# A change to a kernel

A Trainium2 kernel in Tile. Each change is traced through the code before it is run; then its result is given, and at the end why.

## The inputs

From the reference program:

~~~python
D_MODEL = 2048
BATCH = 1
SEQ = 256
DEPTH = 1
CHUNK = 64
PLE_DIM = 256
MIX_WIDTH = D_MODEL
SSM_WIDTH = MIX_WIDTH // 2
SSM_GROUP = 16
SSM_GROUPS = SSM_WIDTH // SSM_GROUP
SSM_STATE = 64
SB_WIDTH = MIX_WIDTH - SSM_WIDTH
SB_HEAD_DIM = 128
SB_HEADS = SB_WIDTH // SB_HEAD_DIM
Q_BLOCK = 128
D_FF = ((8 * D_MODEL // 3 + 255) // 256) * 256
EPS = 1e-6
DT_MIN = 1e-3
DT_MAX = 1e-1
LAMBDA_RE_MAX = -1e-4
kernel_name = "hybrid_s5_stickbreaking_macaron_layer"
_drawn_inputs = setup_inputs
def setup_inputs(seed: int = 0) -> dict:
    key = jax.random.key(seed)
    ks = iter(jax.random.split(key, 40))
    D, F = D_MODEL, D_FF
    G, H, P = SSM_GROUPS, SSM_GROUP, SSM_STATE
    def nrm(shape, scale):
        return scale * jax.random.normal(next(ks), shape, jnp.float32)
    def gain(n):
        return 1.0 + nrm((DEPTH, n), 0.02)
    n_idx = jnp.arange(P, dtype=jnp.float32)
    return {
        "x": nrm((BATCH, SEQ, D), 1.0),
        "p": nrm((DEPTH, BATCH, SEQ, PLE_DIM), 1.0),
        "ffn1_norm": gain(D),
        "ffn1_w_gate": nrm((DEPTH, D, F), D ** -0.5),
        "ffn1_w_up": nrm((DEPTH, D, F), D ** -0.5),
        "ffn1_w_down": nrm((DEPTH, F, D), F ** -0.5),
        "mix_norm": gain(D),
        "w_in": nrm((DEPTH, D, SSM_WIDTH + 3 * SB_WIDTH), D ** -0.5),
        "ssm_lambda_re": -0.5 + nrm((DEPTH, G, P), 0.01),
        "ssm_lambda_im": math.pi * jnp.broadcast_to(n_idx, (DEPTH, G, P)) + nrm((DEPTH, G, P), 0.01),
        "ssm_b_re": nrm((DEPTH, G, P, H), (2 * H) ** -0.5),
        "ssm_b_im": nrm((DEPTH, G, P, H), (2 * H) ** -0.5),
        "ssm_c_re": nrm((DEPTH, G, H, P), (2 * P) ** -0.5),
        "ssm_c_im": nrm((DEPTH, G, H, P), (2 * P) ** -0.5),
        "ssm_log_dt": jax.random.uniform(next(ks), (DEPTH, G), jnp.float32, math.log(DT_MIN), math.log(DT_MAX)),
        "ssm_d": nrm((DEPTH, SSM_WIDTH), 1.0),
        "ssm_w_glu": nrm((DEPTH, SSM_WIDTH, SSM_WIDTH), SSM_WIDTH ** -0.5),
        "ssm_b_glu": nrm((DEPTH, SSM_WIDTH), 0.01),
        "q_norm": gain(SB_HEAD_DIM),
        "k_norm": gain(SB_HEAD_DIM),
        "out_norm_ssm": gain(SSM_WIDTH),
        "out_norm_sb": gain(SB_WIDTH),
        "w_out": nrm((DEPTH, MIX_WIDTH, D), MIX_WIDTH ** -0.5),
        "ffn2_norm": gain(D),
        "ffn2_w_gate": nrm((DEPTH, D, F), D ** -0.5),
        "ffn2_w_up": nrm((DEPTH, D, F), D ** -0.5),
        "ffn2_w_down": nrm((DEPTH, F, D), F ** -0.5),
        "ple_norm": gain(D),
        "w_ple_gate": nrm((DEPTH, D, D), D ** -0.5),
        "w_ple_proj": nrm((DEPTH, PLE_DIM, D), PLE_DIM ** -0.5),
        "ple_post_norm": gain(D),
    }
def setup_inputs(seed=0):
    import zlib
    import numpy as np
    out = dict(_drawn_inputs(seed))
    spreads = {}
    factors = {'ffn1_norm': 7.188,
     'mix_norm': 4.053,
     'ssm_lambda_re': 200.0,
     'ssm_b_re': 3.282,
     'ssm_b_im': 3.354,
     'ssm_c_re': 3.289,
     'ssm_c_im': 3.296,
     'ssm_b_glu': 64.0,
     'q_norm': 8.0,
     'k_norm': 8.0,
     'out_norm_ssm': 58.72,
     'out_norm_sb': 51.536,
     'ffn2_norm': 24.95,
     'ple_norm': 64.0,
     'ple_post_norm': 200.0}
    for name, (base, spread) in spreads.items():
        noise = np.random.default_rng([zlib.crc32(name.encode()), seed]).standard_normal(out[name].shape)
        drawn = base * np.exp(spread * noise) if base else spread * noise
        out[name] = jnp.asarray(drawn.astype(out[name].dtype))
    for name, factor in factors.items():
        out[name] = (out[name] * factor).astype(out[name].dtype)
    return out
~~~

## The kernel

This version passes the check below. Parts that the changes do not touch are left out, as marked.

~~~python
import math
from contextlib import ExitStack, contextmanager
import concourse.bass as bass
import concourse.tile as tile
from concourse import mybir
from concourse._compat import with_exitstack
from concourse.masks import make_identity
F32 = mybir.dt.float32
F32R = mybir.dt.float32r
I32 = mybir.dt.int32
AF = mybir.ActivationFunctionType
ALU = mybir.AluOpType
AX = mybir.AxisListType
# ... lines 14 to 23 left out
NB = 512
# ... lines 25 to 28 left out
def layer_kernel(ctx: ExitStack, tc: tile.TileContext, a: dict, shapes: dict, out: bass.AP):
    nc = tc.nc
    _, T, D = shapes["x"]
# ... lines 32 to 38 left out
    TT = T // P
    ND = D // NB
    KD = D // P
    NF = F // NB
    NR = NG // 2
    NC = T // SL
    assert TT == 2 and NP == 64 and HC == 16 and DH == P and NC == 64 and SW == NH * DH
    cpool = ctx.enter_context(tc.tile_pool(name="const", bufs=1))
    smp = ctx.enter_context(tc.tile_pool(name="small", bufs=9))
    wp = ctx.enter_context(tc.tile_pool(name="wts", bufs=4))
    actp = ctx.enter_context(tc.tile_pool(name="act", bufs=1))
    comp = ctx.enter_context(tc.tile_pool(name="com", bufs=1))
# ... lines 51 to 57 left out
    def get(pool, tag, width=1024, bufs=1):
        return pool.tile([P, width], F32, tag=tag, name=uid(tag), bufs=bufs)
    def com(tag):
        return get(comp, tag, *{"sg": (1024, 1), "h": (1024, 2), "sq": (NB, 1), "mid": (2048, 1)}[tag])
# ... lines 62 to 67 left out
    def small(n=8):
        return smp.tile([P, 8], F32, tag="sm", name=uid("sm"))[:, :n]
# ... lines 70 to 78 left out
    def step():
        for g in list(beside):
            if next(g, beside) is beside:
# ... lines 82 to 85 left out
    def put_off(steps, fn, *args):
        def g():
            for _ in range(steps):
                yield
            fn(*args)
        return start(g())
    def pin(ins):
        return tc.keep_in_program_order(ins)
# ... lines 94 to 98 left out
    def make_masks():
        u = com("h")[:, :P]
# ... lines 101 to 106 left out
    def place_x():
        for t in range(TT):
            x = wp.tile([P, ND, NB], F32, tag="raw", name=uid("x"), bufs=5)
            xt[t][:] = [x[:, n, :] for n in range(ND)]
    def fetch_x(rows):
        place_x()
        for n in range(ND):
# ... lines 114 to 116 left out
    scr_x = dramp.tile([T, D], F32, name="scr_x")
# ... lines 118 to 120 left out
    def load_turned(n):
        turned = com("h" if n != 2 else "sg")
# ... lines 123 to 126 left out
    widths = [KD] * 4 + [NH] * 4 + [1] * 2
# ... lines 128 to 133 left out
    def split(hi, lo, src, scale=None, pinned=False):
        if scale is None:
# ... lines 136 to 142 left out
    def split_each(hi, lo, src, scales):
        for j, scale in enumerate(scales):
            nc.scalar.activation(hi[:, j], src[:, j], AF.Copy, scale=scale)
        for j, scale in enumerate(scales):
# ... lines 147 to 150 left out
    def rsqrt_mean(ss, n, width):
        ms = small(width)
        nc.vector.tensor_scalar(ms, ss, 1.0 / n, EPS, op0=ALU.mult, op1=ALU.add)
        r = small(width)
        nc.scalar.activation(r, ms, AF.Sqrt)
        nc.vector.reciprocal(r, r)
        t = small(width)
        nc.vector.tensor_tensor(out=t, in0=r, in1=r, op=ALU.mult)
        nc.vector.tensor_tensor(out=t, in0=t, in1=ms, op=ALU.mult)
        nc.vector.tensor_scalar(t, t, -0.5, 1.5, op0=ALU.mult, op1=ALU.add)
        nc.vector.tensor_tensor(out=r, in0=r, in1=t, op=ALU.mult)
        return r
# ... lines 163 to 184 left out
        ps = aux()
        for _ in range(n):
            pin(nc.tensor.matmul(ps[:, :P], lhsT=ones, rhs=ones, start=True, stop=True))
    def first_quarters(w, xn):
        rest = com("h")
        raws = [wp.tile([P, 4, NB], F32, tag="raw", name=uid("raw"), bufs=5) for _ in range(2)]
# ... lines 191 to 198 left out
        part = halves("n")
        parts = [[wp.tile([P, 2, NB], F32R, tag=s, name=uid(s)) for s in ("whi", "wlo")] for _ in range(2)]
        for j in range(4):
            xj = rest[:, (j - 1) * T : j * T] if j else gains[:, NCOL:]
            xhi, xlo = (u[:, j, :] for u in part)
# ... lines 204 to 214 left out
        xn.parts[0] = part
# ... lines 216 to 218 left out
    def weight_pair():
# ... lines 220 to 222 left out
        return [
            pool.tile([P, 2, NB], F32R, tag=s, name=uid(s), bufs=3 if pool is extra else None) for s in tags
# ... lines 225 to 230 left out
    def weight_split(raw, nk, own=None):
        for h in range(nk // 2):
            if own:
                hi, lo = (own.tile([P, 2, NB], F32R, name=uid(s)) for s in ("whi", "wlo"))
# ... lines 235 to 238 left out
    def weight_halves(w, k0, nk, n0, own=None):
        raw = wp.tile([P, 4, NB], F32, tag="raw", name=uid("raw"), bufs=5)
        src = w[k0 * P : (k0 + nk) * P, n0 : n0 + NB].rearrange("(j p) n -> p j n", p=P)
        nc.sync.dma_start(raw[:, :nk, :], src)
        return weight_split(raw, nk, own)
    def gemm_half(ps, half, ts, start, stop, cols=slice(0, NB)):
        (ahi, alo), (h, hi, lo) = half
        for j in range(2):
            for t in ts:
                lh = ahi[:, 2 * h + j, t * P : (t + 1) * P]
                ll = alo[:, 2 * h + j, t * P : (t + 1) * P]
                nc.tensor.matmul(ps[t], lhsT=lh, rhs=hi[:, j, cols], start=start and j == 0, stop=False)
                nc.tensor.matmul(ps[t], lhsT=ll, rhs=hi[:, j, cols], start=False, stop=False)
        for j in range(2):
            for t in ts:
                lh = ahi[:, 2 * h + j, t * P : (t + 1) * P]
                nc.tensor.matmul(ps[t], lhsT=lh, rhs=lo[:, j, cols], start=False, stop=stop and j == 1)
    def gemm_block(act, w, n0, nkt, first=()):
        ps = [acc(), acc()]
        for k0 in range(0, nkt, 4):
            part = act(k0 // 4)
            quarter = first[k0 // 4] if k0 // 4 < len(first) else weight_halves(w, k0, min(4, nkt - k0), n0)
            for half in list(quarter):
                k = k0 + 2 * half[0]
                gemm_half(ps, (part, half), range(TT), k == 0, k + 2 == nkt)
                if first and half[0] == 0 and k0 + 4 < nkt:
                    act(k0 // 4 + 1)
                step()
        return ps
    def gemm_pair(act, ws, nkt):
        ps = [[acc(), acc()] for _ in ws]
        last = nkt // 4 - 1
        for ks in (range(last - 1), (last - 1,), (last,)):
            for (w, n0), banks in zip(ws, ps):
                for k in ks:
                    part = act(k)
                    for half in list(weight_halves(w, 4 * k, 4, n0)):
                        gemm_half(banks, (part, half), range(TT), k + half[0] == 0, k == last and half[0] == 1)
                        step()
                if last in ks:
                    yield banks
    def gemm_resident(act, w, n0, nkt, own, own_k, parts=1):
        halves = []
        for k0 in range(0, nkt, 4):
            part = act(k0 // 4)
            for half in weight_halves(w, k0, min(4, nkt - k0), n0, own=own if k0 < own_k else None):
                halves.append((part, half))
        for t in range(TT):
            n = parts if t == TT - 1 else 1
            for c in range(n):
                ps = acc()[:, : NB // n]
                for i, half in enumerate(halves):
                    gemm_half({t: ps}, half, (t,), i == 0, i == len(halves) - 1, slice(c * NB // n, (c + 1) * NB // n))
                yield ps
    class Normed:
        def __init__(self, gain, laid=None, kinds="nnnn", late=1):
            self.early = ND - late
# ... lines 296 to 300 left out
            self.ss = [small(ND) for _ in range(TT)]
            self.r = None
        def block(self, n):
            if self.laid:
                ps = self.laid(n)
            elif n < self.early:
                if n % 2 == 0 or self.mid is None:
                    self.mid = com("mid")
# ... lines 309 to 311 left out
                out = com("h")
                for t in range(TT):
                    turn_blocks(mid, xt[t][n], t, 0, 4)
                soon = n >= ND - 2
# ... lines 316 to 334 left out
        def squares(self, n):
            for t in range(TT):
                pin(nc.scalar.activation(com("sq"), xt[t][n], AF.Square, accum_out=self.ss[t][:, n : n + 1]))
            if n == ND - 1:
                s = small(TT)
                for t in range(TT):
                    nc.vector.tensor_reduce(out=s[:, t : t + 1], in_=self.ss[t], axis=AX.X, op=ALU.add)
                self.r = rsqrt_mean(s, D, TT)
# ... lines 343 to 348 left out
    def whole_rows(pool, parts, pinned=False):
        hi, lo = parts
        u = pool.tile([P, 2, NB], F32, tag="sum", name=uid("whole"), bufs=2)
        added = nc.vector.tensor_tensor(
            out=u.rearrange("p j n -> p (j n)"), in0=hi.bitcast(F32).rearrange("p j t -> p (j t)"),
            in1=lo.bitcast(F32).rearrange("p j t -> p (j t)"), op=ALU.add,
        )
        if pinned:
            pin(added)
        return u.rearrange("p j n -> p (j n)").rearrange("p (j x b) -> p j x b", j=4, b=32)
    def sum_forms(pool, u, kind="n"):
        sums = pool.tile([P, 2, NB], F32, tag="sum", name=uid("rows"), bufs=2)
        s = sums.rearrange("p j n -> p (j n)").rearrange("p (z j x b) -> p z j x b", z=4, j=2, b=32)
        (a11, a21), (a12, a22) = ([u[:, k : k + 2, 4 * t : 4 * t + 4] for t in range(TT)] for k in (0, 2))
        for z, (x, y, op) in enumerate((
            (a21, a22, ALU.subtract), (s[:, 0], a11, ALU.subtract),
            (a11, a21, ALU.subtract), (a12, s[:, 1], ALU.add),
        )):
            nc.vector.tensor_tensor(out=s[:, z], in0=x, in1=y, op=op)
        both = halves(kind)
        split(*both, sums.rearrange("p j n -> p (j n)").rearrange("p (z t) -> p z t", z=4))
        return both
    class Seven:
        def __init__(self, act, sums, ws, pool, turns):
            self.act, self.sums, self.ws, self.pool, self.turns = act, sums, ws, pool, turns
            self.banks = {}
            self.begun = set()
        def bank(self, z):
            if z not in self.banks:
                if z in (1, 2, 4, 5):
                    self.banks[z] = acc()
                else:
                    double = aux()
                    for i, zz in enumerate((6, 7) if z in (6, 7) else (3, 8)):
                        self.banks[zz] = double[:, i * NB : (i + 1) * NB]
                    self.banks[6.7 if z in (6, 7) else 3.8] = double
            return self.banks[z]
        def begin(self, z):
            fresh = z not in self.begun
            self.begun.add(z)
            return fresh
        def product(self, z, left, src, final):
            self.multiply(z, left, self.prepare(src), final)
        def prepare(self, src):
            hi, lo = weight_pair()
            self.last = split(hi, lo, src)
            return hi, lo
        def multiply(self, z, left, parts, final):
            hi, lo = parts
            ps = self.bank(z)
            begin = self.begin(z)
            lh, ll = left
            for j in range(2):
                nc.tensor.matmul(ps, lhsT=lh[j], rhs=hi[:, j], start=begin and j == 0, stop=False)
# ... lines 403 to 406 left out
            t = self.pool.tile([P, 2, NB], F32, tag="sum", name=uid("sum"), bufs=2)
            nc.vector.tensor_tensor(out=t, in0=x, in1=y, op=ALU.add)
            return t
        def load(self, kb):
            raws = []
            for w, n0 in self.ws:
                raw = wp.tile([P, 4, NB], F32, tag="raw", name=uid("raw"), bufs=5)
                nc.sync.dma_start(
                    raw, w[4 * kb * P : 4 * (kb + 1) * P, n0 : n0 + NB].rearrange("(j p) n -> p j n", p=P)
# ... lines 416 to 418 left out
        def lefts(self, kb):
            parts, sums = self.act(kb), self.sums(kb)
# ... lines 421 to 425 left out
        def single(self, kb, one, six, seven):
            b11, b21, b12, b22 = self.load(kb)
            whole, summed = self.lefts(kb)
            final = shared
# ... lines 430 to 437 left out
            nc.scalar.copy(one, self.bank(1))
            self.banks[6] = self.bank(1)
# ... lines 440 to 445 left out
            copied, rest = self.last
            with tc.issue_after(rest):
                added = nc.vector.tensor_tensor(out=six, in0=self.bank(6), in1=one, op=ALU.add)
            with tc.issue_after(copied), tc.issue_after(added.ins):
                parts = self.prepare(b12)
            self.banks[7] = self.bank(1)
            self.multiply(7, summed(2), parts, final)
            put_off(0, nc.vector.tensor_tensor, seven, self.bank(7), six, ALU.add)
            step()
        def chunk(self, kb, final=()):
            if ring[0] is None:
                ring[:] = [self.turns, 0]
            b11, b21, b12, b22 = self.load(kb)
            whole, summed = self.lefts(kb)
            t1 = self.add(b11, b12)
            nc.gpsimd.dma_start(b12, b22, accum_op=ALU.add)
            self.product(1, whole(0, 0), b11, final)
            self.product(5, summed(0), t1, final)
            step()
            t2 = self.add(t1, b22)
            self.product(6, summed(1), t2, final)
            t4 = self.add(t2, b21)
            self.product(4, whole(1, 1), t4, final)
            step()
            self.product(2, whole(1, 0), b21, final)
            self.product(3, summed(3), b22, final)
            copied, rest = self.last
            step()
            with tc.issue_after(copied), tc.issue_after(rest):
                self.product(7, summed(2), b12, final)
            step()
        def column(self, side, kbs, final=False):
            zs = ((2, 4), (3, 8))[side]
            w, n0 = self.ws[side]
            for kb in kbs:
                part = self.act(kb)
                for half in list(weight_halves(w, 4 * kb, 4, n0)):
                    end = final and kb == kbs[-1] and half[0] == 1
                    for t in range(TT):
                        ps = self.bank(zs[t])
                        gemm_half({t: ps}, (part, half), (t,), self.begin(zs[t]), end)
                    step()
    shared = (1, 5, 6, 7)
    def ffn(i, xn, nxt, bg=None):
        wg, wu, wd = (a[f"ffn{i}_w_{s}"][0] for s in ("gate", "up", "down"))
# ... lines 491 to 494 left out
        sevens = pools.enter_context(sums_phase(f"sums{i}"))
# ... lines 496 to 498 left out
        turns = sevens
        sums = []
        mids = {}
        def turned(hp, f, hh):
            pair, n_pair = f // 2, min(2, NF - f // 2 * 2) * 4
            if f % 2 == 0:
                mids[pair] = com("mid")[:, : 128 * TT * n_pair].rearrange(
                    "p (q t f b) -> p q t f b", q=4, t=TT, b=32
                )
            for t in range(TT):
                turn_blocks(mids[pair], hh[:, t * NB : (t + 1) * NB], t, f % 2 * 4, 4)
            if f % 2 or f == NF - 1:
                hf = get(hp, f"hT{pair}", T * n_pair)
                turn_quarters(hf, mids[pair], 8)
                hT.append(by_tile(hf, n_pair))
        for f in range(NF):
            for kb, (at, steps) in enumerate(((2, 8), (5, 11))):
                if bg and f == at:
                    put_off(steps, lambda kb: sums.append(sum_forms(sevens, whole_rows(sevens, xn(kb), pinned=True), "h")), kb)
# ... lines 518 to 523 left out
            if f >= early or f in alone:
                sg, hh = com("sg"), com("h")
                gate_cols, up_cols = ([u[:, t * NB : (t + 1) * NB] for t in range(TT)] for u in (sg, hh))
                def opened(s, g=gate_cols, u=up_cols):
                    nc.scalar.copy(g[0], s.bank(1))
                    nc.vector.tensor_tensor(out=u[0], in0=s.bank(6), in1=g[0], op=ALU.add)
                    nc.vector.tensor_tensor(out=u[1], in0=s.bank(7), in1=u[0], op=ALU.add)
                def gated(s, g=gate_cols, u=up_cols, hh=hh):
                    for z, (ps, other) in enumerate(((s.bank(2), g[0]), (s.bank(4), u[1]))):
                        nc.vector.tensor_tensor(out=g[z], in0=ps, in1=other, op=ALU.add)
                        nc.scalar.activation(g[z], g[z], AF.Silu, scale=xn.rs(z))
                    v = hh.rearrange("p (t n) -> p t n", t=TT)
                    nc.vector.tensor_tensor(
                        out=v, in0=s.bank(5).unsqueeze(1).to_broadcast([P, TT, NB]), in1=v, op=ALU.subtract
                    )
                s = Seven(xn, lambda kb: sums[kb], ((wg, f * NB), (wu, f * NB)), sevens, turns)
                if f == 0:
                    sums.append(sum_forms(sevens, whole_rows(sevens, xn(0))))
                    s.column(0, (1,))
                    s.column(1, (1,))
                    s.chunk(0, shared)
                    put_off(0, opened, s)
                    s.column(0, (2,))
                    s.column(1, (2,))
                    s.column(0, (3,), True)
                    sums.append(sum_forms(sevens, whole_rows(sevens, xn(1))))
                elif f in alone:
                    s.single(0, gate_cols[0], *up_cols)
                    s.column(0, (1, 2, 3), True)
                else:
                    s.chunk(0)
                    s.column(0, (2, 3))
                    s.chunk(1, (*shared, 2, 4))
                    put_off(0, opened, s)
                put_off(0, gated, s)
                def ended(s, g=gate_cols, u=up_cols, hh=hh, f=f, hp=hp):
                    nc.vector.tensor_tensor(out=hh, in0=s.banks[3.8], in1=hh, op=ALU.add)
# ... lines 561 to 565 left out
                s.column(1, (1, 2, 3) if f in alone else (2, 3) if f else (3,), True)
# ... lines 567 to 571 left out
            def gate():
# ... lines 573 to 575 left out
            if f == 0:
                warm_up(10)
                first = first_quarters(wg, xn)
            pg = gemm_block(xn, wg, f * NB, KD, first)
            sg = com("sg")
            if f == 0:
                for n in range(ND):
                    put_off(n, load_x, n)
                    put_off(n + 2, xn.squares, n)
                put_off(6, gate)
            else:
                gate()
            pu = gemm_block(xn, wu, f * NB, KD)
            if prep and f == 0:
                start(prep)
            hh = com("h")
# ... lines 592 to 606 left out
        def opened(s, n):
            sg = com("sg")
            one, six = sg[:, :NB], sg[:, NB:]
            nc.scalar.copy(one, s.bank(1))
            nc.vector.tensor_tensor(out=six, in0=s.bank(6), in1=one, op=ALU.add)
            gather(xt[0][n], one, 0.5)
            for t in range(TT):
                gather(xt[t][n + 1], s.bank(5), 0.5)
            gather(xt[0][n + 1], six, -0.5)
            nc.vector.tensor_tensor(out=one, in0=s.bank(7), in1=six, op=ALU.add)
            gather(xt[1][n], one, 0.5)
            gather(xt[1][n + 1], one, -0.5)
# ... lines 619 to 624 left out
        parts, forms = {}, {}
        def kept(kb):
            if kb not in parts:
                if len(parts) == 2:
                    del parts[next(iter(parts))]
                parts[kb] = act(kb)
            return parts[kb]
        def summed(kb):
            if kb not in forms:
                forms[kb] = sum_forms(sevens, rows(kb))
            return forms.pop(kb) if kb == 0 or n else forms[kb]
        for n in range(0, ND, 2):
            def end(side):
                m = n + side
                for t, z in enumerate(((2, 4), (3, 8))[side]):
                    gather(xt[t][m], s.bank(z), 0.5)
                put_off(0 if m == ND - 2 or m == ND - 1 and m < nxt.early else 2, nxt.block, m)
            s = Seven(kept, summed, ((wd, n * NB), (wd, (n + 1) * NB)), sevens, turns)
            plan = plans[n // 2]
            left = sum(kind == "s" for kind, _ in plan)
            for kind, kb in plan:
                final = (kind, kb) == plan[-1]
                if kind == "f":
                    forms[kb] = sum_forms(sevens, rows(kb))
                    continue
                if kind == "s":
                    left -= 1
                    s.chunk(kb, () if left else shared)
                    if not left:
                        put_off(0, opened, s, n)
                    continue
                for side in range(2):
                    s.column(side, (kb,) if kind == "c" else kb[:: 1 - 2 * side], final)
# ... lines 658 to 667 left out
    def s5_prep(pools):
# ... lines 669 to 672 left out
        scratch = get(base, "s5s", 32 * NR)
# ... lines 674 to 677 left out
        par = get(base, "par", 3 * NR)
# ... lines 679 to 759 left out
        cft = get(base, "cft", 2 * P)
        cfv = cft.rearrange("p (e s q i m) -> p s i q m e", e=2, s=SL, q=NQ, i=2)
        for i, v in enumerate((qr, qi)):
# ... lines 763 to 766 left out
        ps = aux()
# ... lines 768 to 784 left out
        rot = get(sub, "rot", 2 * NR * NC).rearrange("p (i r c) -> p i r c", i=2, c=NC)
# ... lines 786 to 788 left out
        while k < NC:
            for r0, r1 in ((0, NR),) if k < NC // 2 else ((0, NR // 2), (NR // 2, NR)):
# ... lines 791 to 793 left out
                for e in (e1r, e1i):
                    tv.append(get(sub, f"t{len(tv)}")[:, : 2 * n * k].rearrange("p (i r c) -> p i r c", i=2, r=n))
# ... lines 796 to 815 left out
        hq = get(base, "hq").rearrange("p (j l c) -> p j l c", j=2, l=8)
        dd = get(base, "dd", 16 * HC)
        nc.sync.dma_start(dd, a["ssm_d_laid"])
        sub = subs.enter_context(phase("laid"))
        vq = get(sub, "vq", 2 * 9 * HC).rearrange("p (i r) -> p i r", i=2)
        nc.gpsimd.memset(vq, 0.0)
        cfs = scr_coef.rearrange("(g s q x) c -> g s q (x c)", g=2, s=SL, q=NQ)
        def load(q):
            bc, bt, coef = get(sub, "bc", 512, 2), get(sub, "bt"), get(sub, "coef")
# ... lines 825 to 831 left out
        def temps(n):
            return [get(sub, f"t{i}")[:, :n] for i in range(2)]
# ... lines 834 to 836 left out
        for q in range(NQ):
# ... lines 838 to 847 left out
            ce = get(sub, "ce", 2 * 8 * (SL + 1) * HC).rearrange("p (i r k h) -> p i k r h", i=2, r=8, k=SL + 1)
# ... lines 849 to 876 left out
            for i, u in enumerate(both):
# ... lines 878 to 882 left out
            m1 = get(sub, "m1")
# ... lines 884 to 912 left out
    def u_block(pool, n, ps, xn):
        us = com("sg")
# ... lines 915 to 917 left out
    def u_turn(pool, n, us):
        ub = get(pool, "ub")
# ... lines 920 to 925 left out
    def u_part(pool, n, ub):
        ua[n] = get(pool, f"ua{n}")
# ... lines 928 to 931 left out
    def s5_main(pool, zpool):
# ... lines 933 to 936 left out
        def load(q, names):
            for n in names:
                ld[q][n] = get(pool, n, 1024, 2 if n == "rot" else 1)
                nc.sync.dma_start(ld[q][n], scr[n][q])
        m3 = get(pool, "m3", NR * 64).rearrange("p (r c) -> p r c", r=NR)
# ... lines 942 to 948 left out
        def decays(q):
            ld[q]["dec"] = get(pool, "dec")
# ... lines 951 to 976 left out
        def forth(q):
            u, ps = st[q]
            ta, tb = (get(pool, "rt", bufs=3) for _ in range(2))
# ... lines 980 to 982 left out
        def scan(q):
# ... lines 984 to 987 left out
            g = get(pool, "rt", bufs=3)
# ... lines 989 to 992 left out
        def back(q):
            u, g = st[q]
            tc_, td, pr = (get(pool, "rt", bufs=3) for _ in range(3))
# ... lines 996 to 1005 left out
        def outputs(q):
# ... lines 1007 to 1017 left out
            for r in range(4):
                even, own, other = (o + (r % 2 * 2 + r // 2) * NC for o in (0, 256, 512))
                inside(2 * r + 1, own, start=True, stop=True)
                through(1, 0, r, 1, other, start=True)
                inside(2 * r, even, start=True)
                through(1, 1, r, 1, other, stop=True)
# ... lines 1024 to 1026 left out
        def fetch(q):
            yo = com("sq")[:, :256]
# ... lines 1029 to 1034 left out
        def gelu(q):
            if q == 0:
                zs.append(com("mid").rearrange("p (r q w) -> p r q w", r=4, q=NQ))
# ... lines 1038 to 1042 left out
        def channels():
            zt.append(get(zpool, "zt", 2048).rearrange("p (s b c) -> p s b c", s=SL, c=NC))
# ... lines 1045 to 1065 left out
    HB = NB // DH
    def qk_block(pool, dst, n, ps, xn, scale):
        qs, sq = com("sg"), com("h")
# ... lines 1069 to 1071 left out
        ss = small(2 * HB)
        nc.vector.tensor_reduce(out=ss, in_=sq.rearrange("p (h d) -> p h d", d=DH), axis=AX.X, op=ALU.add)
        r = rsqrt_mean(ss, DH, 2 * HB)
# ... lines 1075 to 1087 left out
    def qk_scale(pool, dst, n, pt, scale):
        dst[n] = get(pool, f"{'q' if dst is qT else 'k'}{n}")
        copy = nc.scalar.activation(dst[n], pt, AF.Copy, scale=scale)
        if dst is kT and n == 1:
            pin(copy)
    def attn_scores(pool, begins):
# ... lines 1094 to 1100 left out
        def scores(hp):
            n, h0 = hp // 2, (hp % 2) * 2
# ... lines 1103 to 1108 left out
            for j in range(2):
                hs = (h0 + j) * T
# ... lines 1111 to 1119 left out
        def exps(hp):
            ps, sp = st[hp], get(pool, "sp", W, 2)
# ... lines 1122 to 1147 left out
        def weights(hp):
            sbp[hp] = get(pool, f"w{hp}", W)
            nc.scalar.activation(sbp[hp], st[hp][0][:, :W], AF.Exp)
        for hp, b in enumerate(begins):
            for steps, stage in ((0, scores), (2, exps), (4, logs), (5, parts), (7, passes), (9, weights)):
                put_off(b + steps, stage, hp)
    def rms(steps, sq_acc, n):
        res = []
        def sums():
# ... lines 1157 to 1161 left out
            ss = small(TT)
            nc.vector.tensor_copy(ss, ps[:, : 2 * P].rearrange("p (t o) -> p t o", t=2)[:, :, 0])
            res.append(rsqrt_mean(ss, n, TT))
        put_off(steps, sums)
        return res
    def add_square(pool, total, src, first):
        if first:
            nc.scalar.activation(total, src, AF.Square)
        else:
            sq = get(pool, "sqp", T, 6)
            nc.scalar.activation(sq, src, AF.Square)
            nc.gpsimd.tensor_tensor(out=total, in0=total, in1=sq, op=ALU.add)
    def attn_out(pool, n, parts, sq_acc):
        ps = aux()
# ... lines 1176 to 1203 left out
    def glu(pool, zs):
        w = a["ssm_w_glu"][0]
        sq_acc = get(pool, "sqg", T)
        parts = []
        for n in range(SW // NB):
            ps = [acc(), acc()]
            for k0 in range(0, SW // P, 4):
                zhi, zlo = zs[k0 // 4]
                for h, hi, lo in weight_halves(w, k0, 4, n * NB):
                    for part in range(2):
                        for j in range(2):
                            kt = k0 + 2 * h + j
                            for c in range(4):
# ... lines 1217 to 1219 left out
                                if part == 0:
# ... lines 1221 to 1234 left out
            sg, y = com("sg"), com("h")
# ... lines 1236 to 1242 left out
                su = sg.rearrange("p (c s t k) -> p c s t k", c=4, s=SL, t=TT)[:, :, :, t, :]
                zu = zt[0][:, :, 4 * n : 4 * n + 4, t * NC // TT : (t + 1) * NC // TT].rearrange("p s c k -> p c s k")
                yu = y.rearrange("p (c t s k) -> p c s t k", c=4, s=SL, t=TT)[:, :, :, t, :]
                nc.vector.tensor_tensor(out=yu, in0=su, in1=zu, op=ALU.mult)
            split_each(
                hi, lo, y.rearrange("p (c t) -> p c t", t=T), [col("out_norm_ssm", 4 * n + c) for c in range(4)]
            )
            for c in range(4):
                add_square(pool, sq_acc, y[:, c * T : (c + 1) * T], 4 * n + c == 0)
            parts.append((hi, lo))
        return parts, rms(5, sq_acc, SW)
    n1, nm, n2, npl = Normed("ffn1_norm", load_turned), Normed("mix_norm"), Normed("ffn2_norm", kinds="hhnn", late=0), Normed("ple_norm", late=0)
    ffn(1, n1, nm, s5_prep)
    w_in = a["w_in"][0]
    q0, k0, v0 = SW, SW + NH * DH, SW + 2 * NH * DH
    mix, s5p, atp = ExitStack(), ExitStack(), ExitStack()
    mixp = mix.enter_context(phase("mix"))
    pool = s5p.enter_context(phase("s5"))
    s5_main(pool, mixp)
    for n in range(2):
        u_block(pool, n, gemm_block(nm, w_in, n * NB, KD), nm)
    q_scale = small(1)
    nc.vector.tensor_scalar(q_scale, col("q_norm", 0), DH ** -0.5, None, op0=ALU.mult)
    for n in range(2):
        qk_block(mixp, qT, n, gemm_block(nm, w_in, q0 + n * NB, KD), nm, q_scale)
        qk_block(mixp, kT, n, gemm_block(nm, w_in, k0 + n * NB, KD), nm, col("k_norm", 0))
    s5p.close()
    pool = atp.enter_context(phase("attn"))
    zs, ysb = [], []
    sqa = get(pool, "sqa", T)
    put_off(11, glu_in, zs, 0)
    put_off(13, glu_in, zs, 1)
    attn_scores(pool, (6, 7, 16, 19))
    put_off(16, attn_out, pool, 0, ysb, sqa)
    vt = [get(pool, f"v{t}") for t in range(TT)]
    def values(n, ps):
        for t in range(TT):
            pin(nc.scalar.activation(vt[t][:, n * NB : (n + 1) * NB], ps[t], AF.Copy, scale=nm.rs(t)))
    for n in range(2):
        put_off(2, values, n, gemm_block(nm, w_in, v0 + n * NB, KD))
    put_off(12, attn_out, pool, 1, ysb, sqa)
    yss, rss = glu(pool, zs)
    rsb = rms(9, sqa, NH * DH)
    w_out = a["w_out"][0]
    sides = [w_out[side * SW : (side + 1) * SW, :] for side in range(2)]
    both = gemm_pair(lambda k: yss[k], [(sides[0], n * NB) for n in range(2)], SW // P)
    for n, side in ((0, 0), (1, 0), (0, 1), (1, 1), (2, 0), (2, 1), (3, 0), (3, 1)):
        y, r = ((yss, rss), (ysb, rsb))[side]
        ps = next(both) if n < 2 and not side else gemm_block(lambda k: y[k], sides[side], n * NB, SW // P)
        for t in range(TT):
            nc.vector.scalar_tensor_tensor(
                out=xt[t][n], in0=ps[t], scalar=r[0][:, t : t + 1], in1=xt[t][n], op0=ALU.mult, op1=ALU.add
            )
        if side:
            for t in range(TT):
                nc.gpsimd.dma_start(scr_x[t * P : (t + 1) * P, n * NB : (n + 1) * NB], xt[t][n])
            put_off(0 if n == ND - 1 else 2, n2.block, n)
    atp.close()
    mix.close()
    ffn(2, n2, npl)
    fin = ctx.enter_context(phase("ple"))
    pT = [fin.tile([P, PD // P, T], F32R, name=f"pT{i}") for i in range(2)]
    pg = get(fin, "pg", D)
    def fetch_p():
        rows = com("sq")
        nc.sync.dma_start(rows, a["p_turned"])
        split(pT[0], pT[1], rows.rearrange("p (j t) -> p j t", t=T))
    def fetch_gain():
        nc.sync.dma_start(pg, a["ple_post_norm"][0].partition_broadcast(P))
        put_off(5, nc.scalar.activation, pg, pg, AF.Copy, 0.0, -0.5)
    put_off(7, fetch_gain)
    put_off(12, fetch_p)
    ss = [small(ND) for _ in range(TT)]
    es = [get(fin, f"e{n}") for n in range(ND)]
    def ple(n, t, gate, proj):
        sl = slice(t * NB, (t + 1) * NB)
        nc.vector.tensor_tensor(out=gate[:, sl], in0=proj, in1=gate[:, sl], op=ALU.mult)
        nc.scalar.activation(com("sq"), gate[:, sl], AF.Square, accum_out=ss[t][:, n : n + 1])
        nc.vector.tensor_tensor(
            out=es[n][:, sl], in0=gate[:, sl], in1=pg[:, n * NB : (n + 1) * NB], op=ALU.mult
# ... lines 1323 to 1392 stand in the diff
    nc.vector.tensor_reduce(out=early, in_=ss[t][:, : ND - 1], axis=AX.X, op=ALU.add)
    nc.vector.tensor_scalar(early, early, 1.0 / D, EPS, op0=ALU.mult, op1=ALU.add)
    cols = [slice(t * NB + c * W, t * NB + (c + 1) * W) for c in range(2)]
    def es_part(c):
        pin(nc.gpsimd.tensor_tensor(
            out=es[n][:, cols[c]], in0=gate[:, cols[c]], in1=pg[:, n * NB + c * W : n * NB + (c + 1) * W], op=ALU.mult
        ))
    for c, (ahead, total) in enumerate(((early, part), (part, ms))):
        pin(nc.vector.tensor_tensor(out=gate[:, cols[c]], in0=next(projs), in1=gate[:, cols[c]], op=ALU.mult))
        square = small(1)
        pin(nc.vector.scalar_tensor_tensor(
            out=com("sq")[:, :W], in0=gate[:, cols[c]], scalar=1.0, in1=gate[:, cols[c]], op0=ALU.mult, op1=ALU.mult,
            accum_out=square,
        ))
        if c:
            pin(nc.vector.tensor_scalar(total, square, 1.0 / D, ahead, op0=ALU.mult, op1=ALU.add))
        else:
            pin(nc.gpsimd.tensor_scalar(total, square, 1.0 / D, ahead, op0=ALU.mult, op1=ALU.add))
        es_part(c)
    by_pe = 2
    both = aux()
    pin(nc.tensor.matmul(both[:, :NB], lhsT=ident, rhs=xt[t][by_pe], start=True, stop=False, skip_group_check=True))
    for _ in range(10):
        pin(nc.tensor.matmul(
            both[:, NB:], lhsT=ident_r, rhs=pT[0].rearrange("p j t -> p (j t)"), start=True, stop=True,
            skip_group_check=True,
        ))
    both = both[:, :NB]
    pin(nc.scalar.activation(root, ms, AF.Sqrt))
    pin(nc.vector.reciprocal(r, root))
    pin(nc.vector.scalar_tensor_tensor(out=tmp, in0=r, scalar=ms, in1=r, op0=ALU.mult, op1=ALU.mult))
    pin(nc.vector.scalar_tensor_tensor(out=r, in0=tmp, scalar=-3.0, in1=r, op0=ALU.add, op1=ALU.mult))
    diag = own.tile([P, P], F32, name="diag")
    nc.scalar.activation(diag, ident, AF.Copy, scale=r)
    nc.tensor.matmul(
        both, lhsT=diag, rhs=es[by_pe][:, t * NB : (t + 1) * NB], start=False, stop=True, skip_group_check=True
    )
    for n_ in range(ND):
        if n_ != by_pe:
            add(t, n_, r)
    nc.scalar.copy(xt[t][by_pe], both)
    nc.scalar.dma_start(out[0, t * P : (t + 1) * P, by_pe * NB : (by_pe + 1) * NB], xt[t][by_pe])
_INS = ["x", "not_ahead", "ffn1_w_gate", "ffn1_w_up", "ffn1_w_down", "w_in", "ssm_w_glu", "w_out", "ffn2_w_gate", "ffn2_w_up",
        "ffn2_w_down", "w_ple_gate", "w_ple_proj", "ple_post_norm", "turned", "p_turned", "ssm_par",
        "ssm_bc", "ssm_b_turned",
        "ssm_d_laid"]
def steps_order(n):
    import numpy as np
    return np.arange(n).reshape(-1, P // SL, SL).transpose(0, 2, 1).reshape(-1)
def laid_out(inputs):
    import numpy as np
    a = {n: np.asarray(v) for n, v in inputs.items()}
    def turned(v):
        return v.T.reshape(-1, P, v.shape[0]).transpose(1, 0, 2).reshape(P, -1)
    def halves(v):
        v = v.reshape(-1, 2, *v.shape[1:]).copy()
        v[1::2] = v[1::2, ::-1].copy()
        v = v.reshape(-1, 4, 2, *v.shape[1:]).swapaxes(1, 2).reshape(v.shape)
        return np.moveaxis(v, 0, 2).reshape(P, v.shape[0], *v.shape[3:])
    def eights(re, im):
        v = np.stack([halves(re), halves(im)], 2)
        return v.reshape(P, v.shape[1] // 8, -1)
    b = [a[n][0] for n in ("ssm_b_re", "ssm_b_im")]
    c = [a[n][0].transpose(0, 2, 1) for n in ("ssm_c_re", "ssm_c_im")]
    bt = np.stack(b).reshape(2, -1, 8, 2, *b[0].shape[1:]).transpose(3, 5, 1, 0, 2, 4)
    bt = np.repeat(bt.reshape(2, 1, bt.shape[1], -1), SL, 1).reshape(P, -1)
    d = a["ssm_d"][0].reshape(-1, 2, b[0].shape[2]).copy()
    d[1::2] = d[1::2, ::-1].copy()
    dl = np.zeros((4, 2 * d.shape[2], 2, d.shape[0] // 4, d.shape[2]), d.dtype)
    for h in range(d.shape[2]):
        dl[:, h, :, :, h] = d[:, :, h].reshape(-1, 4, 2).transpose(1, 2, 0)
    states = a["ssm_lambda_re"].shape[2]
    order = steps_order(a["x"].shape[1])
    x = a["x"][0][order]
    step = order[:P]
    return {
        "x": x[None],
        "not_ahead": (step[:, None] >= step[None, :]).astype(np.float32),
        "turned": np.concatenate([*(a[n][0].reshape(-1, P).T for n in COLUMNS), turned(x)], 1),
        "p_turned": turned(a["p"][0, 0][order]),
# ... lines 1473 to 1498 left out
~~~

## The check

Each version is built for the chip and then run in the instruction-level simulator with its race detector on. The run must end, and the outputs must be finite and agree with the reference within bounds. A version can fail by a data race, a semaphore race, a deadlock, NaN or inf, wrong values, a read of memory that it has not written, or a refusal by the build. The simulator fills memory that was never written with NaN and refuses most reads of bytes that still belong to an earlier tile. Tile gives a tile its slot at its first write; tiles of one tag take their slots in the order in which the code first writes them, while other ready work may be reordered; a deadlock over slots is found when the kernel is built.

## Change 1, to the kernel above

~~~diff
--- before.py
+++ after.py
@@ -1323,70 +1323,83 @@
         )
     def sigmoid(sg, t, ps):
         return nc.scalar.activation(sg[:, t * NB : (t + 1) * NB], ps, AF.Sigmoid, scale=npl.rs(t))
-    def gate_block(ps):
-        gate = com("h")
-        for t in range(TT):
-            sigmoid(gate, t, ps[t])
-        return gate
     def proj_block(n, gate):
         ps = gemm_block(lambda k: pT, a["w_ple_proj"][0], n * NB, PD // P)
         for t in range(TT):
             ple(n, t, gate, ps[t])
     wg = a["w_ple_gate"][0]
-    g0, g1 = es[2:]
-    h0, h1 = ([g[:, t * NB : (t + 1) * NB] for t in range(TT)] for g in (g0, g1))
-    def opened(s):
+    gates = es[2:]
+    def columns(pair):
+        return ([g[:, t * NB : (t + 1) * NB] for t in range(TT)] for g in gates[2 * pair : 2 * pair + 2])
+    def opened(s, pair):
+        h0, h1 = columns(pair)
         nc.scalar.copy(h0[0], s.bank(1))
         nc.vector.tensor_tensor(out=h1[0], in0=s.bank(6), in1=h0[0], op=ALU.add)
         nc.vector.tensor_tensor(out=h1[1], in0=s.bank(7), in1=h1[0], op=ALU.add)
-    def crossed(s):
-        v = g1.rearrange("p (t n) -> p t n", t=TT)
+    def gated(s, pair):
+        h0, h1 = columns(pair)
+        v = gates[2 * pair + 1].rearrange("p (t n) -> p t n", t=TT)
+        nc.vector.tensor_tensor(out=h0[0], in0=s.bank(2), in1=h0[0], op=ALU.add)
+        nc.vector.tensor_tensor(out=h0[1], in0=s.bank(4), in1=h1[1], op=ALU.add)
+        for t in range(TT):
+            sigmoid(gates[2 * pair], t, h0[t])
         nc.vector.tensor_tensor(
             out=v, in0=s.bank(5).unsqueeze(1).to_broadcast([P, TT, NB]), in1=v, op=ALU.subtract
         )
-    def gated(s):
-        for t, (ps, other) in enumerate(((s.bank(2), h0[0]), (s.bank(4), h1[1]))):
-            nc.vector.tensor_tensor(out=h0[t], in0=ps, in1=other, op=ALU.add)
-            sigmoid(g0, t, h0[t])
-        crossed(s)
     with sums_phase("sums3") as sevens:
         forms = {1: sum_forms(sevens, whole_rows(sevens, npl(1)), "h")}
+        def second_form():
+            forms[2] = sum_forms(sevens, whole_rows(sevens, npl(2)), "h")
         s = Seven(npl, forms.get, ((wg, 0), (wg, NB)), sevens, sevens)
         s.column(0, (0,))
         s.column(1, (0,))
         s.chunk(1, shared)
-        put_off(0, opened, s)
+        put_off(0, opened, s, 0)
         s.column(0, (2,))
         s.column(1, (2,))
+        put_off(0, second_form)
         s.column(0, (3,), True)
-        put_off(0, gated, s)
+        put_off(0, gated, s, 0)
         s.column(1, (3,), True)
-        nc.vector.tensor_tensor(out=g1, in0=s.banks[3.8], in1=g1, op=ALU.add)
+        nc.vector.tensor_tensor(out=gates[1], in0=s.banks[3.8], in1=gates[1], op=ALU.add)
         for t in range(TT):
-            sigmoid(g1, t, h1[t])
+            sigmoid(gates[1], t, gates[1][:, t * NB : (t + 1) * NB])
+        s = Seven(npl, forms.get, ((wg, 2 * NB), (wg, 3 * NB)), sevens, sevens)
+        gates += [com("h"), com("h")]
+        s.chunk(1)
+        s.column(0, (0, 3))
+        s.chunk(2, (*shared, 2, 4))
+        opened(s, 1)
+        gated(s, 1)
     own = ctx.enter_context(phase("own"))
-    proj_block(0, g0)
-    proj_block(1, g1)
-    proj_block(2, gate_block(gemm_block(npl, wg, 2 * NB, KD)))
+    for n in range(ND - 1):
+        proj_block(n, gates[n])
+    gate = gates[n + 1]
     n = ND - 1
-    gate = com("h")
-    gates = gemm_resident(npl, a["w_ple_gate"][0], n * NB, KD, own, KD - 8)
+    last = [(npl(kb), half) for kb in (0, 3) for half in weight_halves(wg, 4 * kb, 4, n * NB, own=own)]
     projs = gemm_resident(lambda k: pT, a["w_ple_proj"][0], n * NB, PD // P, own, PD // P, 2)
+    def last_gate(t):
+        z = (3, 8)[t]
+        for part, half in last:
+            gemm_half({t: s.bank(z)}, (part, half), (t,), s.begin(z), half is last[-1][1])
+        g = gate[:, t * NB : (t + 1) * NB]
+        pin(nc.vector.tensor_tensor(out=g, in0=s.bank(z), in1=g, op=ALU.add))
+        pin(sigmoid(gate, t, g))
     def add(t, n_, r):
         x, g = xt[t][n_], es[n_][:, t * NB : (t + 1) * NB]
         nc.vector.scalar_tensor_tensor(out=x, in0=g, scalar=r, in1=x, op0=ALU.mult, op1=ALU.add)
         nc.sync.dma_start(out[0, t * P : (t + 1) * P, n_ * NB : (n_ + 1) * NB], x)
     t = 0
-    sigmoid(gate, t, next(gates))
+    last_gate(t)
     ple(n, t, gate, next(projs))
-    s = small(1)
-    nc.vector.tensor_reduce(out=s, in_=ss[t], axis=AX.X, op=ALU.add)
-    r = rsqrt_mean(s, D, 1)
+    total = small(1)
+    nc.vector.tensor_reduce(out=total, in_=ss[t], axis=AX.X, op=ALU.add)
+    r = rsqrt_mean(total, D, 1)
     nc.vector.tensor_scalar(r, r, -2.0, None, op0=ALU.mult)
     for n_ in range(ND):
         add(t, n_, r)
     t = 1
-    pin(sigmoid(gate, t, next(gates)))
+    last_gate(t)
     pin(nc.scalar.activation(small(1), ones[:, :1], AF.Sqrt))
     W = NB // 2
     early, part, ms, root, r, tmp = (small(1) for _ in range(6))
~~~

### Trace

1. Hunks in order.
 - `gate_block` goes.
 - `g0, g1` become the list `gates = es[2:]`. `opened` and `gated` take a `pair`, and `crossed` is folded into `gated`.
 - `second_form` adds `forms[2]` from the "sum" tag and halves of kind "h".
 - A second `Seven` covers columns 2·NB and 3·NB with chunks 1 and 2 and column (0, 3) on side 0. It takes four `acc` banks and two `aux` doubles, with two `com("h")` tiles as outputs.
 - `gemm_resident` for the gate becomes the list `last` of eight `own` tiles, and `last_gate` finishes banks 3 and 8.
 - `s` is renamed `total` in the final sum, and the t = 0 sigmoid is now pinned.

2. Names in the list. `gates = es[2:]` is a slice, so a new list: `gates += [com("h"), com("h")]` leaves `es` at four entries. `columns(0)` slices 0:2 and gives es[2], es[3]. `columns(1)` slices 2:4 and gives the two h tiles. Each generator unpacks into exactly two lists. `sigmoid(gates[1], t, gates[1][:, ...])` is the former `h1[t]`.

3. Does reordering `gated` spoil a value? `h0[1] = bank(4) + h1[1]` is issued before `v = bank(5) - v` overwrites h1, and h0[0] reads only itself and bank 2. Both sigmoids read h0 alone. The values match the old order, so this place is closed by the position of the `v` line.

4. K coverage of pair 1. KD = 16, so there are quarters 0..3.
 - Side 0: `chunk(1)`, `column(0, (0, 3))`, `chunk(2, (*shared, 2, 4))`. Banks 2 and 4 are begun in chunk 1, since `begin` gives True once, added to by the column, and stopped in chunk 2. This is the ffn pattern (chunk 0, column 2, 3, chunk 1).
 - Side 1: quarters 1 and 2 come through the chunks, while quarters 0 and 3 come from `for kb in (0, 3)` with `n * NB` = 3·NB. Every quarter is counted once.

5. `last_gate(0)`: z = 3. Bank 3 was begun by `product(3, ...)` in chunk 1, so `begin(3)` is False for all four halves and they accumulate. `last_gate(1)`: z = 8. No chunk calls `product(8, ...)`, so `begin(8)` is True on the first half, False on the other three, and `start and j == 0` gives one start.
 The stop test `half is last[-1][1]` compares tuple identity with the stored tuple, so it is true on the fourth half only. Could bank 8's start clear bank 3? The double is 2·NB fp32 and each slice is 512 values, one bank. The Trainium skill (PSUM page) has the zero region as the one 2 KiB bank of the output, so bank 3's bits stay.

6. Algebra at the end. After `gated(s, 1)`, gates[3] holds bank5 − (1+6) in column half 0 and bank5 − (1+6+7) in half 1. Pair 0 adds `banks[3.8]` over both halves. Here `g = bank(z) + g` adds 3 to half 0 and 8 to half 1, which is the same split. The sigmoid then scales by `npl.rs(t)`, as in pair 0.

7. Is `s` still the second Seven inside `last_gate`? The closure reads `s` at call time. After the second `s = Seven(...)` the only former rebinding, `s = small(1)`, is now `total`. The tail printed after the diff uses `square`, `ms`, `r`, and does not bind `s`. `part` is rebound to `small(1)` only after `last_gate(1)`, and the loop inside has its own local `part`. `n` is ND−2 = 2 when `gate = gates[n + 1]` runs, so gates[3]; then n = 3.

8. When does `forms[2]` exist? `put_off(0, second_form)` comes before `s.column(0, (3,), True)`, whose two halves each call `step()`. The body of `start` is left out, but even a start deferred to the next step puts it there. `chunk(2)` comes much later, so `forms.get(2)` is not None. `forms[1]` is not popped, so chunk 1 of pair 1 can read it again.

9. Slots of kind "h". Two forms now live together beside four "n" parts of `npl`. `n2` has kinds "hhnn", so two "h" pairs live at once in passing code, and the background forms of ffn 1 also make two. Their readers have ended by now. The body of `halves` is left out; these counts show at least two.

10. "sum" slots, two. `second_form` takes whole and rows. Chunk 1's t1, t2, t4 have their readers (splits and adds) issued earlier. In chunk 2, t4 waits for t1, whose readers are product 5's split and the t2 add, neither of which waits on t4. No cycle arises.

11. h slots, two. `npl.block` outputs are consumed before. gates[2] is first written by `nc.scalar.copy(h0[0], ...)`, gates[3] by the next add, in the order of allocation. No later line asks for "h": `proj_block` uses only `com("sq")` through `ple`, and `fetch_p` uses "sq". So holding gates[3] to the end blocks nothing.

12. es overwrites. proj n = 0 reads es[2] and writes es[0]. n = 1 reads es[3] and writes es[1]. n = 2 reads an h tile and writes es[2], whose gate use ended at n = 0. n = 3 writes es[3]. These are tile dependencies in program order, which Tile tracks.

13. PSUM slots. The bodies of `acc` and `aux` are left out; the Seven uses four single banks (1, 2, 4, 5) and two doubles, eight banks. `opened` and `gated` of pair 1 read 1, 2, 4, 5, 6, 7, which frees the singles for the projections and the 6.7 double for `both = aux()`. The 3.8 double stays live to `last_gate(1)`. The first pair's 3.8 double is read by the `gates[1]` add before the second Seven's product 3 needs it, and that add waits for nothing of pair 1. No cycle shows.
 While VectorE reads bank 3, TensorE may write bank 8; the PSUM page makes different banks safe.

14. Space and raws. Old `own`: k0 = 0 and 4, two quarters × two halves × hi and lo = 8 tiles of 4 KiB. New `last`: the same 8, then the same 2 for `projs` and `diag`. There is no growth. `x` holds two of five "raw" slots, a chunk two, and a column one in turn, as in the feed-forward. `last` is built after the sums phase closes and touches no `sevens` tile.

15. Pins. The t = 0 add and sigmoid are now pinned, in code order and in dependency order: the add waits for PE work traced before it, and the sigmoid for the add. Of the later pinned items, `last_gate(1)` and the Sqrt follow both. VectorE reads one PSUM and one SBUF operand and writes fp32 SBUF, which is legal.

16. Deferred loads. `fetch_gain` at 7 steps plus 5, and `fetch_p` at 12, fall within pair 0, which makes 2+2+4+2+2+2+2 = 16 steps. `pg` and `pT` are written before the first projection.

17. Weighing. No fault was found in coverage, flags, names, slots or order. The riskiest access is the late accumulation into bank 3 across the closed phase. The once-only `begin`, the held 3.8 double and the rename to `total` close it. Remaining doubt lies in the unseen `halves`, `ring` and `acc` bodies and a little extra rounding from a second chunk, which the feed-forward already bears. The forecast is a pass.

Verdict before the run: it passes the check (chance of passing: 86 in 100).

### Result

The version passed the check. It also gave the right result on a Trainium2 chip.

## Why change 1 passed

A near version deadlocked:

~~~text
DeadlockException: Deadlock detected!
Tile raw_2819_15110 (needed by I-15111, InstDMACopy from kernel.py::242) is waiting for a slot of tag 'raw' of pool 'wts' (bufs=5); all of that tag's slots are held by raw_2785_14978, raw_2786_14980, raw_2814_15076, x_2342_12725, x_2343_12726.
Tile rows_2795_15009 (needed by I-15010, InstTensorTensor from kernel.py::367) is waiting for a slot of tag 'sum' of pool 'sums3' (bufs=2); all of that tag's slots are held by sum_2787_14982, whole_2794_15007.
If the tiles on a line above must be live at the same time, raise bufs= for their tag or give some of them another tag.
  line 1506, in kernel: with tile.TileContext(nc) as tc:
~~~

From that version to this one:

~~~diff
--- before.py
+++ after.py
@@ -1358,7 +1358,7 @@
         s.column(0, (2,))
         s.column(1, (2,))
+        put_off(0, second_form)
         s.column(0, (3,), True)
         put_off(0, gated, s, 0)
-        put_off(2, second_form)
         s.column(1, (3,), True)
         nc.vector.tensor_tensor(out=gates[1], in0=s.banks[3.8], in1=gates[1], op=ALU.add)
~~~

The tightest place is the "sum" tag of `sums3`, with `bufs=2`. `second_form` needs both slots together: `whole_rows` fills one, and `sum_forms` reads it while filling the "rows" tile. `put_off(0, second_form)` stands before `s.column(0, (3,), True)`, so both tiles are allocated and first written before pair 1's `s.chunk(1)` allocates `t1`.

In the near version, `put_off(2, second_form)` stood before `s.column(1, (3,), True)`, which calls `step()` only twice. The tile names show the form was built inside the next chunk: `raw_2785`, `raw_2786` and `sum_2787` (likely its `t1`) come before `whole_2794` and `rows_2795`.

There `t1` and the whole tile hold both slots. `rows_2795` waits for `t1`, whose last reader is `t2 = self.add(t1, b22)`. The output of that add is itself a "sum" tile, first written after the rows tile in code order, so it queues behind `rows_2795`. That closes the cycle.

The raw line likely follows from it: `b22` is a view of one of the chunk's held raws, and that raw cannot be released before that same add has read it. The rule, that tiles of one tag get slots in the code's write order, is the stated Tile behaviour; the message confirms the holders.

The trace in hindsight. The forecast was right. Step 8 decided it by placing the form before the chunk, and step 10 by finding no wait cycle among `t1`, `t2` and `t4`. Step 10 did not ask what happens if the form falls between `t1` and `t2`, and step 17 ranked bank 3 as the riskiest access instead of the two "sum" slots. Step 8 allowed for the left-out `start`; steps 9 and 13 partly rested on the left-out `halves`, `acc` and `aux`. The pass settles those doubts for the build, and the numeric comparison settles the rounding doubt for the inputs checked.

To carry over. When a deferred callback allocates tiles of a tag with few slots, count the `step()` calls to find where it runs, then check that it does not fall between a tile of that tag and the reader whose own output needs another slot of the same tag.
